# A change to a kernel

A Trainium2 kernel in Tile. Each change is traced through the code before it is run; then its result is given, and at the end why.

## The inputs

From the reference program:

~~~python
D_MODEL = 1024
BATCH = 1
SEQ = 1024
DEPTH = 1
N_META = 16
SSD_HEAD_DIM = 64
SSD_INNER = D_MODEL
SSD_HEADS = SSD_INNER // SSD_HEAD_DIM
SSD_GROUPS = 2
SSD_STATE = 128
SSD_CONV = 4
CHUNK = 128
SB_HEAD_DIM = 64
SB_WIDTH = D_MODEL
SB_HEADS = SB_WIDTH // SB_HEAD_DIM
Q_BLOCK = 128
MIX_WIDTH = SSD_INNER + SB_WIDTH
D_FF = 256 * ((8 * D_MODEL // 3 + 255) // 256)
FFN_CONV = 3
EPS = 1e-6
XBC_WIDTH = SSD_INNER + 2 * SSD_GROUPS * SSD_STATE
OFF_Z = 0
OFF_XBC = OFF_Z + SSD_INNER
OFF_DT = OFF_XBC + XBC_WIDTH
OFF_Q = OFF_DT + SSD_HEADS
OFF_K = OFF_Q + SB_WIDTH
OFF_V = OFF_K + SB_WIDTH
IN_COLS = OFF_V + SB_WIDTH
D_MIX = D_MODEL
NORM_EPS = 1e-6
GLA_HEADS = 4
GLA_DK = 64
GLA_DV = 128
GLA_KW = GLA_HEADS * GLA_DK
GLA_VW = GLA_HEADS * GLA_DV
GLA_GATE_RANK = 16
GLA_TAU = 16.0
GLA_CHUNK = 64
RWKV_HEAD = 64
RWKV_W = D_MIX - GLA_VW
RWKV_HEADS = RWKV_W // RWKV_HEAD
RWKV_DECAY_RANK = 64
RWKV_A_RANK = 64
RWKV_GN_EPS = 64e-5
GLA_IN = sum(GLA_SPLITS)
def setup_inputs(seed=0):
    out = dict(first_inputs(seed))
    for name, value in second_inputs(seed + 1).items():
        if name != "x":
            out[name + "_2"] = value
    return out
def setup_inputs(seed=0):
    import zlib
    import numpy as np
    out = dict(_drawn_inputs(seed))
    spreads = {}
    factors = {'ssd_conv_b': 5.757,
     'ffn_conv_b': 8.0,
     'gla_gate_bias_2': 5.15,
     'gla_norm_w_2': 4.399,
     'rwkv_w_up_2': 5.16,
     'rwkv_a0_2': 6.796,
     'rwkv_k_k_2': 15.944,
     'rwkv_k_a_2': 3.761,
     'rwkv_ln_w_2': 4.801,
     'rwkv_ln_b_2': 22.3}
    for name, (base, spread) in spreads.items():
        noise = np.random.default_rng([zlib.crc32(name.encode()), seed]).standard_normal(out[name].shape)
        drawn = base * np.exp(spread * noise) if base else spread * noise
        out[name] = __import__('jax').numpy.asarray(drawn.astype(out[name].dtype))
    for name, factor in factors.items():
        out[name] = (out[name] * factor).astype(out[name].dtype)
    return out
~~~

## The kernel

This version passes the check below. Parts that the changes do not touch are left out, as marked.

~~~python
from contextlib import ExitStack
import numpy as np
import concourse.bass as bass
import concourse.tile as tile
from concourse import mybir
F32 = mybir.dt.float32
F32R = mybir.dt.float32r
AF = mybir.ActivationFunctionType
ALU = mybir.AluOpType
PSUM = bass.MemoryType.PSUM
D = 1024
SEQ = 1024
META = 16
L = META + SEQ
SKIP = 14
NY = L - SKIP
KD = 8
NT = 9
TW = 114
T0 = 128
GW = 342
FF = 2816
KF = FF // 128
EPS = 1e-6
TOFF = [0] + [T0 + TW * i for i in range(NT - 1)]
TLEN = [T0] + [TW] * (NT - 1)
PIECES = [(0, 356), (356, 342), (698, 342)]
C_XBC, C_DT, C_Q, C_K, C_V = 1024, 2560, 2576, 3600, 4624
VECS = {}
NVEC = 0
def _vec(name, n):
    global NVEC
    VECS[name] = (NVEC, n)
    NVEC += n
for _n, _c in (
    ("mix_pre_g", 8), ("ssd_norm_g", 8), ("sb_norm_g", 8), ("mix_post_g", 8),
    ("ffn_pre_g", 8), ("ffn_post_g", 8), ("norm_w_2", 8), ("final_norm_w_2", 8),
    ("conv_w0", 12), ("conv_w1", 12), ("conv_w2", 12), ("conv_w3", 12), ("conv_b", 12),
    ("ssd_d", 8),
    ("fconv_w0", 22), ("fconv_w1", 22), ("fconv_w2", 22), ("fconv_b", 22),
    ("mu", 13), ("w0", 4), ("a0", 4), ("k_k", 4), ("k_a", 4), ("r_k", 4),
    ("ln_w", 4), ("ln_b", 4), ("gla_b", 2), ("gla_g", 1),
):
    _vec(_n, _c)
W1_TILES = (
    [C_XBC + 1024 + 128 * i for i in range(4)]
    + [c for i in range(8) for c in (C_XBC + 128 * i, 128 * i)]
    + [c for i in range(8) for c in (C_Q + 128 * i, C_K + 128 * i, C_V + 128 * i)]
)
W1_BC = 0
W1_XZ = 4
W1_QKV = 20
L2_GQ, L2_GK, L2_GV, L2_GL, L2_GG, L2_R = 0, 256, 512, 1024, 1040, 1552
W2_TILES = (
    [L2_R + 1536]
    + [L2_R + 512 * j + 128 * i for i in range(4) for j in (1, 0, 2)]
    + [L2_R + 1664 + 128 * i for i in range(4)]
    + [L2_GQ + 128 * i for i in range(2)]
    + [L2_GK + 128 * i for i in range(2)]
    + [L2_GV + 128 * i for i in range(4)]
    + [L2_GG + 128 * i for i in range(4)]
)
class K:
    def __init__(self, ctx, tc, io, dump=None, stop=None):
        self.ctx, self.tc, self.nc, self.io = ctx, tc, tc.nc, io
        self.dump = dump or (lambda *a: None)
        self.stop = stop
        self.uid = 0
    def nm(self, s):
        self.uid += 1
        return f"{s}_{self.uid}"
    def t(self, pool, shape, tag, dt=F32, bufs=None):
        kw = {} if bufs is None else {"bufs": bufs}
        return pool.tile(list(shape), dt, tag=tag, name=self.nm(tag), **kw)
    def ps(self, tag):
        g = "mm" if tag == "mm" else "x"
        return self.pp.tile([128, 512], F32, tag=g, name=self.nm(tag), bufs=3 if g == "mm" else 5)
    def vec(self, name, i):
        return self.V[:, VECS[name][0] + i : VECS[name][0] + i + 1]
    def setup(self):
        ctx, tc, nc = self.ctx, self.tc, self.nc
        self.cp = ctx.enter_context(tc.tile_pool(name="cp", bufs=1))
        self.wp = ctx.enter_context(tc.tile_pool(name="wp", bufs=2))
        self.apool = ctx.enter_context(tc.tile_pool(name="ap", bufs=1))
        self.pp = ctx.enter_context(tc.tile_pool(name="pp", bufs=1, space=PSUM))
        self.dr = ctx.enter_context(tc.tile_pool(name="dr", bufs=1, space=bass.MemoryType.DRAM))
        c = self.cp
        self.V = self.t(c, [128, NVEC], "V")
        nc.sync.dma_start(out=self.V, in_=self.io["vec"])
        self.ident = self.t(c, [128, 128], "ident")
        nc.gpsimd.memset(self.ident, 0.0)
        nc.gpsimd.affine_select(
            out=self.ident, in_=self.ident, compare_op=ALU.not_equal, fill=1.0, base=0,
            pattern=[[-1, 128]], channel_multiplier=1,
        )
        self.ones = self.t(c, [128, 128], "ones")
        nc.vector.memset(self.ones, 1.0)
        self.tri = self.t(c, [128, 128], "tri")
        nc.gpsimd.affine_select(
            out=self.tri, in_=self.ones, compare_op=ALU.is_ge, fill=0.0, base=0,
            pattern=[[1, 128]], channel_multiplier=-1,
        )
    def split(self, hi, lo, src):
        self.nc.scalar.activation(hi, src, AF.Copy)
        self.nc.vector.tensor_tensor(lo, src, hi.bitcast(F32), ALU.subtract)
    def weight(self, src, m=128):
        nc = self.nc
        raw = self.t(self.wp, [128, KD, m], "wraw")
        nc.sync.dma_start(out=raw, in_=src)
        hi = self.t(self.wp, [128, KD, m], "whi", F32R)
        lo = self.t(self.wp, [128, KD, m], "wlo", F32R)
        self.split(hi, lo, raw)
        return hi, lo
    def mm3(self, out, w, xh, xl, cols, first=True, last=True):
        nc = self.nc
        wh, wl = w
        nk = wh.shape[1]
        for k in range(nk):
            nc.tensor.matmul(out, wh[:, k, :], xh[:, k, cols], start=first and k == 0, stop=False)
            nc.tensor.matmul(out, wh[:, k, :], xl[:, k, cols], start=False, stop=False)
            nc.tensor.matmul(out, wl[:, k, :], xh[:, k, cols], start=False, stop=last and k == nk - 1)
    def project_g(self, w, pieces, evac, m=128):
        for i, (off, n) in enumerate(pieces):
            ps = self.ps("mm")
            self.mm3(ps[:m, :n], w, self.ah, self.al, slice(off, off + n))
            evac(i, ps[:m, :n])
            yield
    def project(self, w, pieces, evac, m=128):
        for _ in self.project_g(w, pieces, evac, m):
            pass
    @staticmethod
    def weave(main, fill, rate):
        due = 0.0
        for _ in main:
            due += rate
            while due >= 1.0:
                due -= 1.0
                next(fill, None)
        for _ in fill:
            pass
    def rinv_c(self, pool, acc, nt, w, width, tag="ri_s"):
        nc = self.nc
        ps = self.ps("tr")
        for i in range(nt):
            nc.tensor.matmul(ps[:w, i : i + 1], acc[:, i * w : (i + 1) * w], self.ones[:, 0:1], start=True, stop=True)
        s = self.t(pool, [128, 16], tag)
        v = self.t(self.cp, [128, 16], "ri_v")
        a = self.t(self.cp, [128, 16], "ri_a")
        v, s, a = (x[:w, :nt] for x in (v, s, a))
        nc.vector.tensor_scalar(v, ps[:w, :nt], 1.0 / width, EPS, ALU.mult, ALU.add)
        self.rsqrt(s, v, a)
        return s
    def rinv_b(self, pool, s):
        nc = self.nc
        w, nt = s.shape
        R = self.t(pool, [128, nt * w], "ri_R")
        per = 512 // w
        for j in range(0, nt, per):
            n = min(per, nt - j)
            pr = self.ps("tr")
            for i in range(n):
                nc.tensor.matmul(
                    pr[:, i * w : (i + 1) * w], s[:, j + i : j + i + 1].to_broadcast([w, 128]),
                    self.ident[:w, :w], start=True, stop=True,
                )
            nc.scalar.activation(R[:, j * w : (j + n) * w], pr[:, : n * w], AF.Copy)
        return R
    def rinv(self, pool, acc, nt, w, width):
        return self.rinv_b(pool, self.rinv_c(self.cp, acc, nt, w, width))
    def sumsq(self, pool, acc, src, first):
        nc = self.nc
        if first:
            nc.scalar.activation(acc, src, AF.Square)
        else:
            sq = self.t(pool, list(acc.shape), "sq")
            nc.scalar.activation(sq, src, AF.Square)
            nc.vector.tensor_tensor(acc, acc, sq, ALU.add)
    def acts(self):
        self.ah = self.t(self.apool, [128, KD, L], "ah", F32R)
        self.al = self.t(self.apool, [128, KD, L], "al", F32R)
    def normalise(self, pool, k, src, g, R, n):
        nc = self.nc
        xn = self.t(pool, [128, n], "xn", bufs=2)
        nc.vector.scalar_tensor_tensor(xn, src, g, R, ALU.mult, ALU.mult)
        self.split(self.ah[:, k, :n], self.al[:, k, :n], xn)
    def norm_in(self):
        nc = self.nc
        with self.tc.tile_pool(name="n0", bufs=1) as p:
            xT = self.t(p, [128, KD, L], "xT")
            acc = self.t(p, [128, L], "acc")
            for k in range(KD):
                nc.sync.dma_start(out=xT[:, k, :], in_=self.io["xT"][k])
                self.sumsq(p, acc, xT[:, k, :], k == 0)
            R = self.rinv(p, acc, 10, 104, D)
            self.acts()
            for k in range(KD):
                self.normalise(p, k, xT[:, k, :], self.vec("mix_pre_g", k), R, L)
    def ssd(self):
        nc, tc = self.nc, self.tc
        with ExitStack() as st:
            p1 = st.enter_context(tc.tile_pool(name="s1", bufs=1))
            p = st.enter_context(tc.tile_pool(name="s2", bufs=1))
            ident = self.ident
            dtb = self.t(p1, [16, 1], "dtb")
            nc.sync.dma_start(out=dtb, in_=self.io["dt_bias"])
# ... lines 206 to 212 left out
            def ev_dt(i, ps):
                o, n = PIECES[i]
                nc.scalar.activation(dtf[:, o : o + n], ps, AF.Identity, bias=dtb)
            self.project(wdt, PIECES, ev_dt, m=16)
            dt = self.t(p1, [128, NT, 16], "dt")
            pt = self.ps("tr")
            for c in range(NT):
                nc.tensor.transpose(pt[: TLEN[c], 16 * c : 16 * c + 16], dtf[:, TOFF[c] : TOFF[c] + TLEN[c]], ident[:16, :16])
            xb = self.t(p1, [128, NT, 16], "xb")
            nc.gpsimd.memset(xb, 0.0)
            nc.vector.tensor_copy(xb[:, 0, :], pt[:, 0:16])
            nc.vector.tensor_copy(xb[:TW, 1:, :], pt[:TW, 16 : 16 * NT].rearrange("p (c h) -> p c h", h=16))
            self.softplus(p1, dt, xb, [128, NT, 16])
            self.dump("dt", dt)
            adt = self.t(p1, [128, NT, 16], "adt")
            nc.vector.tensor_tensor(adt, dt, negA[:, None, :].to_broadcast([128, NT, 16]), ALU.mult)
            acs = self.t(p1, [128, NT, 16], "acs")
            nc.gpsimd.memset(acs, 0.0)
            pa = self.ps("tr")
            pe = self.ps("tr")
            for c in range(NT):
# ... lines 234 to 248 left out
                ph = self.ps("tr")
# ... lines 250 to 269 left out
                def ev(i, ps):
                    o, n = PIECES[i]
                    nc.scalar.activation(u[:, 3 + o : 3 + o + n], ps, AF.Copy)
# ... lines 273 to 279 left out
            def bc(g):
                Bf = self.t(p, [128, L], "xf", bufs=2)
                yield from conv_tile(8 + g, Bf)
                C = self.t(p1, [128, L], f"C{g}")
# ... lines 284 to 288 left out
                for cs in ((0,), (1, 2, 3, 4), (5, 6, 7, 8)):
                    pt = self.ps("tr")
                    pc = self.ps("sc")
                    n = TLEN[cs[0]]
                    lo = SKIP if cs[0] == 0 else 0
                    for i, c in enumerate(cs):
                        o = TOFF[c]
                        nc.tensor.transpose(pt[:n, 128 * i : 128 * i + 128], Bf[:, o : o + n], ident)
                        nc.tensor.matmul(pc[:n, TW * i : TW * i + TW], Bf[:, o : o + n], C[:, o + lo : o + n], start=True, stop=True)
                    m = len(cs)
                    nc.scalar.activation(bt[:n, cs[0] : cs[0] + m, :], pt[:n, : 128 * m], AF.Copy)
                    nc.vector.tensor_tensor(
                        cb[:n, cs[0] : cs[0] + m, :], pc[:n, : TW * m].rearrange("p (c l) -> p c l", l=TW),
                        self.tri[:n, None, lo:n].to_broadcast([n, m, TW]), ALU.mult,
                    )
                    yield
                Btok.append(bt)
                CBm.append(cb)
            ssq = self.t(p1, [128, NY], "ssq")
            xz = {}
            def proj_xz(hp):
                xf = self.t(p, [128, L], "xf", bufs=2)
                sz = self.t(p, [128, NY], "sz", bufs=2)
                xz[hp] = xf, sz
                yield from conv_tile(hp, xf)
                wz = self.weight(self.io["w_in"][W1_XZ + 2 * hp + 1])
                yield from self.project_g(
                    wz, [(SKIP + GW * i, GW) for i in range(3)],
                    lambda i, ps: nc.scalar.activation(sz[:, GW * i : GW * i + GW], ps, AF.Silu),
                )
            def process(hp):
                g = hp // 4
                xf, sz = xz[hp]
                xd = self.t(p, [128, NT, 128], "xdt", bufs=1)
                xs = self.t(p, [128, NT, 128], "xds", bufs=1)
                for cs in ((0,), (1, 2, 3, 4), (5, 6, 7, 8)):
                    pt = self.ps("tr")
                    n = TLEN[cs[0]]
                    m = len(cs)
                    for i, c in enumerate(cs):
                        nc.tensor.transpose(pt[:n, 128 * i : 128 * i + 128], xf[:, TOFF[c] : TOFF[c] + n], ident)
                    for dst, src, sc in ((xd, pt[:n, : 128 * m].rearrange("p (c h d) -> p c h d", h=2, d=64), dt),
                                         (xs, None, dec)):
                        dv = dst[:n, cs[0] : cs[0] + m, :].rearrange("p c (h d) -> p c h d", h=2)
                        if src is None:
                            src = xd[:n, cs[0] : cs[0] + m, :].rearrange("p c (h d) -> p c h d", h=2)
                        s4 = sc[:n, cs[0] : cs[0] + m, 2 * hp : 2 * hp + 2, None].to_broadcast([n, m, 2, 64])
                        (nc.vector if dst is xd else nc.gpsimd).tensor_tensor(dv, src, s4, ALU.mult)
                    yield
                prev = self.t(p, [128, NT, 128], "prev", bufs=1)
                for c in range(NT - 1):
                    n = TLEN[c]
                    pst = self.ps("tr")
                    nc.tensor.matmul(pst[:, :128], Btok[g][:n, c, :], xs[:n, c, :], start=True, stop=True)
                    if c == 0:
                        nc.vector.tensor_copy(prev[:, 1, :], pst[:, :128])
                    else:
                        for h in range(2):
                            nc.vector.scalar_tensor_tensor(
                                prev[:, c + 1, 64 * h : 64 * h + 64], prev[:, c, 64 * h : 64 * h + 64],
                                cd[:, c, 2 * hp + h : 2 * hp + h + 1], pst[:, 64 * h : 64 * h + 64], ALU.mult, ALU.add,
                            )
                    if c % 2:
                        yield
                yg = self.t(p, [128, NY], "yg", bufs=2)
                for gi in range(3):
                    py = self.ps("pv")
                    for h in range(2):
                        hh = 2 * hp + h
                        l0 = SKIP + GW * gi
                        pb = self.ps("sc")
                        nc.tensor.matmul(
                            pb[:, :GW], sel[:, hh : hh + 1].to_broadcast([48, 128]), acsT[:, l0 : l0 + GW],
                            start=True, stop=True,
                        )
                        ea = self.t(p, [128, GW], "ea", bufs=2)
                        nc.scalar.activation(ea, pb[:, :GW], AF.Exp)
                        E = self.t(p, [128, GW], "E", bufs=2)
                        for i in range(3):
                            nc.vector.tensor_scalar(
                                E[:, TW * i : TW * i + TW], pb[:, TW * i : TW * i + TW],
                                acs[:, 3 * gi + i, hh : hh + 1], 0.0, ALU.subtract, ALU.min,
                            )
                        nc.scalar.activation(E, E, AF.Exp)
                        nc.vector.tensor_tensor(E, E, CBm[g][:, 3 * gi : 3 * gi + 3, :].rearrange("p c l -> p (c l)"), ALU.mult)
                        nc.vector.tensor_tensor(ea, ea, Cf[g][:, l0 : l0 + GW], ALU.mult)
                        for i in range(3):
                            c = 3 * gi + i
                            n = TLEN[c]
                            o = py[64 * h : 64 * h + 64, TW * i : TW * i + TW]
                            nc.tensor.matmul(o, xd[:n, c, 64 * h : 64 * h + 64], E[:n, TW * i : TW * i + TW], start=True, stop=c == 0)
                            if c:
                                nc.tensor.matmul(o, prev[:, c, 64 * h : 64 * h + 64], ea[:, TW * i : TW * i + TW], start=False, stop=True)
                        yield
                    ys = yg[:, GW * gi : GW * gi + GW]
                    nc.vector.scalar_tensor_tensor(
                        ys, xf[:, SKIP + GW * gi : SKIP + GW * gi + GW], self.vec("ssd_d", hp), py[:, :GW], ALU.mult, ALU.add
                    )
                    nc.vector.tensor_tensor(ys, ys, sz[:, GW * gi : GW * gi + GW], ALU.mult)
                self.sumsq(p, ssq, yg, hp == 0)
                nc.sync.dma_start(out=self.d_yg[hp], in_=yg)
                self.dump(f"yg{hp}", yg)
                yield
            for g in range(2):
                for _ in bc(g):
                    pass
            for _ in proj_xz(0):
                pass
            for hp in range(8):
                self.weave(process(hp), proj_xz(hp + 1) if hp < 7 else iter(()), 6 / 14)
            self.r_ssd = self.rinv_c(self.cp, ssq, NT, TW, D, "r_ssd")
    def attention(self):
        nc, tc = self.nc, self.tc
        with ExitStack() as st:
            p1 = st.enter_context(tc.tile_pool(name="t1", bufs=1))
            p = st.enter_context(tc.tile_pool(name="t2", bufs=1))
            ident = self.ident
            zero = self.t(p1, [128, 1], "zero")
            nc.gpsimd.memset(zero, 0.0)
            ssq = self.t(p1, [128, NY], "ssq")
            qkv = {}
            def proj(hp):
                s2 = {}
                qkv[hp] = s2
                for a, nmx in enumerate("qk"):
                    w = self.weight(self.io["w_in"][W1_QKV + 3 * hp + a])
                    hi = self.t(p, [128, L], nmx + "h", F32R, bufs=2 if nmx == "q" else 1)
                    lo = self.t(p, [128, L], nmx + "l", F32R, bufs=2 if nmx == "k" else 1)
                    def ev(i, ps):
                        o, n = PIECES[i]
                        self.split(hi[:, o : o + n], lo[:, o : o + n], ps)
                    yield from self.project_g(w, PIECES, ev)
                    second = lo if nmx == "q" else hi
                    for b in range(2):
                        s = self.t(p, [128, L], f"s{nmx}{b}", F32R, bufs=2)
                        for half, src in ((0, hi), (1, second)):
                            nc.sync.dma_start(
                                out=s[64 * half : 64 * half + 64, :].bitcast(F32), in_=src[64 * b : 64 * b + 64, :].bitcast(F32)
                            )
                        s2[nmx, b] = s
                    s2[nmx] = hi, lo
                w = self.weight(self.io["w_in"][W1_QKV + 3 * hp + 2])
                vf = self.t(p, [128, L], "vf")
                s2["v"] = vf
                def evv(i, ps):
                    o, n = PIECES[i]
                    nc.scalar.activation(vf[:, o : o + n], ps, AF.Copy)
                yield from self.project_g(w, PIECES, evv)
            def attend(hp):
                s2 = qkv[hp]
                vf = s2["v"]
                v2 = self.t(p, [128, NT, 2, 128], "v2", F32R, bufs=1)
                for cs in ((0,), (1, 2, 3, 4), (5, 6, 7, 8)):
                    pt = self.ps("tr")
                    n, m = TLEN[cs[0]], len(cs)
                    for i, c in enumerate(cs):
                        nc.tensor.transpose(pt[:n, 128 * i : 128 * i + 128], vf[:, TOFF[c] : TOFF[c] + n], ident)
                    src = pt[:n, : 128 * m].rearrange("p (c h d) -> p c h d", h=2, d=64)
                    self.split(v2[:n, cs[0] : cs[0] + m, :, 0:64], v2[:n, cs[0] : cs[0] + m, :, 64:128], src)
                yield
                o = self.t(p, [128, NY], "o", bufs=1)
                for b in range(2):
                    for g in range(3):
                        bts = []
                        for i in range(3 * g, 3 * g + 3):
                            W = T0 + TW * i
                            qc = slice(SKIP + TW * i, SKIP + TW * i + TW)
                            kp = self.t(p, [TW, L + 1], "kp", bufs=3)
                            bt = self.t(p, [TW, W], "bt", bufs=4)
                            nc.gpsimd.memset(kp[:, W : W + 1], 1.0)
                            npc = -(-W // 512)
                            step = -(-W // (2 * npc)) * 2
                            for c0 in range(0, W, step):
                                n = min(step, W - c0)
                                ps = self.ps("sc")
                                kc = slice(c0, c0 + n)
                                nc.tensor.matmul(ps[:TW, :n], s2["q", b][:, qc], s2["k", b][:, kc], start=True, stop=False)
                                nc.tensor.matmul(
                                    ps[:TW, :n], s2["q"][0][64 * b : 64 * b + 64, qc], s2["k"][1][64 * b : 64 * b + 64, kc],
                                    start=False, stop=True,
                                )
                                nc.scalar.activation(kp[:, kc], ps[:TW, :n], AF.Sigmoid, scale=-0.125)
                                nc.scalar.activation(bt[:, kc], ps[:TW, :n], AF.Sigmoid, scale=0.125)
                            dn = TLEN[i]
                            for x, fill in ((kp, 1.0), (bt, 0.0)):
                                nc.gpsimd.affine_select(
                                    out=x[:, W - dn : W], in_=x[:, W - dn : W], compare_op=ALU.is_gt, fill=fill,
                                    base=SKIP if i == 0 else 0, pattern=[[-1, dn]], channel_multiplier=1,
                                )
                            kr = kp[:, :W][:, ::-1]
                            nc.vector.tensor_tensor_scan(kr, kr, zero[:TW].to_broadcast([TW, W]), 1.0, ALU.mult, ALU.max)
                            nc.vector.tensor_tensor(bt, bt, kp[:, 1 : W + 1], ALU.mult)
                            bts.append(bt)
                            yield
                        pv = self.ps("pv")
                        nj = 3 * g + 3
                        for j in range(nj):
                            n = TLEN[j]
                            i0 = max(j, 3 * g) - 3 * g
                            pt = self.ps("tr")
                            for i in range(i0, 3):
                                nc.tensor.transpose(
                                    pt[:n, TW * i : TW * i + TW], bts[i][:, TOFF[j] : TOFF[j] + n], ident[:TW, :TW]
                                )
                            wh = self.t(p, [128, GW], "wh", F32R, bufs=2)
                            wl = self.t(p, [128, GW], "wl", F32R, bufs=2)
                            cs = slice(TW * i0, GW)
                            self.split(wh[:n, cs], wl[:n, cs], pt[:n, cs])
                            nc.tensor.matmul(pv[:, cs], v2[:n, j, b, :], wh[:n, cs], start=j == 0, stop=False)
                            nc.tensor.matmul(pv[:, cs], v2[:n, j, b, :], wl[:n, cs], start=False, stop=j == nj - 1)
                            if j % 3 == 2:
                                yield
                        tmp = self.t(p, [128, GW], "otmp", bufs=2)
                        rows = slice(64 * b, 64 * b + 64)
                        nc.scalar.activation(tmp[rows, :], pv[64:128, :GW], AF.Copy)
                        nc.vector.tensor_tensor(o[rows, GW * g : GW * g + GW], pv[0:64, :GW], tmp[rows, :], ALU.add)
                nc.sync.dma_start(out=self.d_o[hp], in_=o)
                self.dump(f"o{hp}", o)
                if hp == 0:
                    nc.scalar.activation(ssq, o, AF.Square)
                else:
                    sq = self.t(p, [128, L + 1], "kp", bufs=3)
                    nc.scalar.activation(sq[:, :NY], o, AF.Square)
                    nc.vector.tensor_tensor(ssq, ssq, sq[:, :NY], ALU.add)
                yield
            for _ in proj(0):
                pass
            for hp in range(8):
                self.weave(attend(hp), proj(hp + 1) if hp < 7 else iter(()), 9 / 32)
            self.r_sb = self.rinv_c(self.cp, ssq, NT, TW, D, "r_sb")
    def load_act(self, pool, src, n, tag="ld", bufs=2):
        x = self.t(pool, [128, n], tag, bufs=bufs)
        self.nc.sync.dma_start(out=x, in_=src)
        return x
    def residual(self, pool, mix, gname, Rm, res, n, skip, dst, gnext, nt, w):
        nc = self.nc
        acc = self.t(pool, [128, n], "racc")
        for m in range(8):
            x = self.load_act(pool, res(m), n, "res")
            nc.vector.scalar_tensor_tensor(mix[:, m, :], mix[:, m, :], self.vec(gname, m), Rm, ALU.mult, ALU.mult)
            nc.vector.tensor_tensor(mix[:, m, :], mix[:, m, :], x, ALU.add)
            self.sumsq(pool, acc, mix[:, m, :], m == 0)
            nc.sync.dma_start(out=dst[m], in_=mix[:, m, skip:])
        R = self.rinv(pool, acc, nt, w, D)
        self.acts()
        for k in range(KD):
            self.normalise(pool, k, mix[:, k, :], self.vec(gnext, k), R, n)
    def mix(self):
        nc, tc = self.nc, self.tc
        pieces = [(GW * i, GW) for i in range(3)]
        with tc.tile_pool(name="m1", bufs=1) as p:
            mix = self.t(p, [128, 8, NY], "mix")
            ssq = self.t(p, [128, NY], "ssq_mix")
            for half, (src, rc, g) in enumerate(((self.d_yg, self.r_ssd, "ssd_norm_g"), (self.d_o, self.r_sb, "sb_norm_g"))):
                R = self.rinv_b(p, rc)
                self.acts()
                for k in range(KD):
                    x = self.load_act(p, src[k], NY)
                    self.normalise(p, k, x, self.vec(g, k), R, NY)
                for m in range(8):
                    w = self.weight(self.io["w_out"][half, m])
                    def ev(i, ps):
                        d = mix[:, m, GW * i : GW * i + GW]
                        if half == 0:
                            nc.scalar.activation(d, ps, AF.Copy)
                        else:
                            nc.vector.tensor_tensor(d, ps, d, ALU.add)
                    self.project(w, pieces, ev)
                    if half:
                        self.sumsq(p, ssq, mix[:, m, :], m == 0)
            R = self.rinv(p, ssq, NT, TW, D)
            self.residual(p, mix, "mix_post_g", R, lambda m: self.io["xT"][m, :, SKIP:], NY, 2, self.d_h1, "ffn_pre_g", NT, TW)
            self.dump("h1", mix)
    def ffn(self):
        nc, tc = self.nc, self.tc
        p3 = [(GW * i, GW) for i in range(3)]
        p2 = [(512 * i, 512) for i in range(2)]
        off = NY - SEQ
        with ExitStack() as st:
            p = st.enter_context(tc.tile_pool(name="f1", bufs=1))
            f = self.t(p, [128, 8, SEQ], "f")
            ssq = self.t(p, [128, SEQ], "ssq_f")
            chunks = [range(0, 6), range(6, 12), range(12, 17), range(17, 22)]
            with tc.tile_pool(name="f2", bufs=1) as p_:
                for ci, ch in enumerate(chunks):
                    hid = []
                    for m in ch:
                        w = self.weight(self.io["w_up"][m])
                        u = self.t(p_, [128, NY], "gu", bufs=2)
                        self.project(w, p3, lambda i, ps: nc.scalar.activation(u[:, GW * i : GW * i + GW], ps, AF.Copy))
                        a = self.t(p_, [128, SEQ], "ga", bufs=2)
                        nc.scalar.activation(a, u[:, 2:], AF.Identity, scale=self.vec("fconv_w2", m), bias=self.vec("fconv_b", m))
                        for q in range(2):
                            nc.vector.scalar_tensor_tensor(a, u[:, q : q + SEQ], self.vec(f"fconv_w{q}", m), a, ALU.mult, ALU.add)
                        nc.scalar.activation(a, a, AF.Gelu_apprx_tanh)
                        w = self.weight(self.io["w_up"][KF + m])
                        hh = self.t(p_, [128, SEQ], "hh", F32R, bufs=6)
                        hl = self.t(p_, [128, SEQ], "hl", F32R, bufs=6)
                        def ev(i, ps):
                            s = slice(512 * i, 512 * i + 512)
                            nc.vector.tensor_tensor(a[:, s], a[:, s], ps, ALU.mult)
                            self.split(hh[:, s], hl[:, s], a[:, s])
                        self.project(w, [(off + o, n) for o, n in p2], ev)
                        hid.append((hh, hl))
                    nk = len(hid)
                    for m in range(8):
                        raw = self.t(self.wp, [128, nk, 128], "wraw")
                        nc.sync.dma_start(out=raw, in_=self.io["w_down"][m, :, ch[0] : ch[0] + nk, :])
                        wh = self.t(self.wp, [128, nk, 128], "whi", F32R)
                        wl = self.t(self.wp, [128, nk, 128], "wlo", F32R)
                        self.split(wh, wl, raw)
                        for i in range(2):
                            s = slice(512 * i, 512 * i + 512)
                            ps = self.ps("mm")
                            for k, (hh, hl) in enumerate(hid):
                                nc.tensor.matmul(ps, wh[:, k, :], hh[:, s], start=k == 0, stop=False)
                                nc.tensor.matmul(ps, wh[:, k, :], hl[:, s], start=False, stop=False)
                                nc.tensor.matmul(ps, wl[:, k, :], hh[:, s], start=False, stop=k == nk - 1)
                            if ci == 0:
                                nc.scalar.activation(f[:, m, s], ps, AF.Copy)
                            else:
                                nc.vector.tensor_tensor(f[:, m, s], ps, f[:, m, s], ALU.add)
                        if ci == len(chunks) - 1:
                            self.sumsq(p_, ssq, f[:, m, :], m == 0)
            self.dump("f", f)
            pr = st.enter_context(tc.tile_pool(name="f3", bufs=1))
            R = self.rinv(pr, ssq, 8, 128, D)
            self.residual(pr, f, "ffn_post_g", R, lambda m: self.d_h1[m], SEQ, 0, self.d_h2, "norm_w_2", 8, 128)
            self.dump("h2", f)
    def layer2(self):
        nc, tc = self.nc, self.tc
        p2 = [(512 * i, 512) for i in range(2)]
        ident = self.ident
        with ExitStack() as st:
            pc = st.enter_context(tc.tile_pool(name="l2c", bufs=1))
# ... lines 624 to 628 left out
            mu0 = VECS["mu"][0]
            nc.vector.tensor_scalar(omu, self.V[:, mu0 : mu0 + 13], -1.0, 1.0, ALU.mult, ALU.add)
            rst = self.t(pc, [128, 8, 64], "rst")
            nc.gpsimd.memset(rst, 1.0)
# ... lines 633 to 637 left out
            id2 = self.t(pc, [128, 64], "id2")
            nc.gpsimd.tensor_copy(id2[0:64, :], ident[0:64, 0:64])
            nc.gpsimd.tensor_copy(id2[64:128, :], ident[64:128, 64:128])
            msk = self.t(pc, [128, 128], "msk")
            for r in range(2):
                rows = slice(64 * r, 64 * r + 64)
                nc.gpsimd.tensor_copy(msk[rows, 0:64], self.tri[rows, 64 * r : 64 * r + 64])
                nc.gpsimd.tensor_tensor(msk[rows, 64:128], msk[rows, 0:64], id2[rows, :], ALU.subtract)
# ... lines 646 to 648 left out
            with tc.tile_pool(name="rw", bufs=1) as p:
                self.rwkv(p)
                w = self.weight(self.io["w_glr"], 16)
                def evg(i, ps):
                    x = self.t(p, [128, 512], "fill", bufs=2)
                    nc.scalar.activation(x[:16], ps, AF.Copy)
                    nc.sync.dma_start(out=self.d_glr[:, 512 * i : 512 * i + 512], in_=x[:16])
                self.project(w, p2, evg, m=16)
            if self.stop == "rwkv":
                return
            with tc.tile_pool(name="gl", bufs=1) as p:
                self.gla(p)
# ... lines 661 to 667 left out
        with tc.tile_pool(name="fin", bufs=1) as p:
# ... lines 669 to 677 left out
                def ev(i, ps):
                    s = slice(512 * i, 512 * i + 512)
                    nc.vector.tensor_tensor(x3[:, m, s], ps, x[:, s], ALU.add)
                self.project(w, p2, ev)
                self.sumsq(p, acc, x3[:, m, :], m == 0)
            R = self.rinv(p, acc, 8, 128, D)
# ... lines 684 to 687 left out
    def shifted(self, p, ti, mi, tag, bufs=1):
        nc = self.nc
        w = self.weight(self.io["w_in2"][ti])
        u = self.t(p, [128, 1 + SEQ], tag, bufs=bufs)
        nc.gpsimd.memset(u[:, 0:1], 0.0)
        self.project(
            w, [(512 * i, 512) for i in range(2)],
            lambda i, ps: nc.scalar.activation(u[:, 1 + 512 * i : 513 + 512 * i], ps, AF.Copy),
        )
        return u
    def mixed(self, p, u, mi, dst, o, n):
        nc = self.nc
        t = self.t(p, [128, n], "mxt", bufs=2)
        nc.scalar.activation(t, u[:, 1 + o : 1 + o + n], AF.Copy, scale=self.l2["omu"][:, mi : mi + 1])
        src = u[:, o : o + n]
        if len(dst.shape) == 3:
            c = dst.shape[1]
            src = src.rearrange("p (c t) -> p c t", c=c)
            t = t.rearrange("p (c t) -> p c t", c=c)
        nc.vector.scalar_tensor_tensor(dst, src, self.vec("mu", mi), t, ALU.mult, ALU.add)
    def filler(self, p, ti, k, fn=AF.Copy):
        nc = self.nc
        w = self.weight(self.io["w_in2"][ti])
        def ev(i, ps):
            x = self.t(p, [128, 512], "fill", bufs=2)
            nc.scalar.activation(x, ps, fn)
            nc.sync.dma_start(out=self.d_g[k][:, 512 * i : 512 * i + 512], in_=x)
        self.project(w, [(512 * i, 512) for i in range(2)], ev)
    def rwkv(self, p):
# ... lines 717 to 724 left out
        for pr in range(4):
            us = [self.shifted(p, 1 + 3 * pr + j, 0, t) for j, t in enumerate(("uk", "ur", "uv"))]
            M = self.t(p, [128, 64], "M", bufs=2)
            nc.gpsimd.memset(M, 0.0)
            for hf in range(2):
                M = self.rwkv_job(p, pr, hf, wa, us, M)
            for _ in range((2, 3, 4, 7)[pr]):
                self.filler(p, *fill.pop(0))
    def rwkv_job(self, p, pr, hf, wa, us, M):
        nc = self.nc
        L2 = self.l2
        ident, rst, bo, id2, msk, wua = self.ident, L2["rst"], L2["bo"], L2["id2"], L2["msk"], L2["wua"]
        NU, NCH, HT = 16, 8, 512
        T = lambda shape, tag, bufs=1: self.t(p, shape, tag, bufs=bufs)
# ... lines 739 to 745 left out
            ps = self.ps("sc")
# ... lines 747 to 755 left out
        nc.scalar.activation(Di, c3(lw), AF.Exp, scale=-1.0)
        DC = T([128, NCH, 1], "DC", 2)
        nc.gpsimd.tensor_copy(DC, D65[:, :, 64:65])
        RPV = T([128, NCH, 256], "RPV", 2)
        QC = T([128, NCH, 128], "QC")
# ... lines 761 to 764 left out
        sq = T([128, HT], "mxt", 2)
        nc.scalar.activation(sq, k0, AF.Square, scale=self.vec("k_k", pr))
        pn = self.ps("tr")
# ... lines 768 to 772 left out
        pk = self.ps("tr")
# ... lines 774 to 791 left out
        SB = T([128, NU, 128], "SB", 2)
        AB = T([128, NU, 64], "AB")
        PBV = T([128, NU, 128], "PBV")
        for q in range(0, NU, 4):
            ps = self.ps("sc")
# ... lines 797 to 804 left out
        XA = T([128, 32, 32], "XA")
# ... lines 806 to 816 left out
        pbn = self.ps("sc")
# ... lines 818 to 821 left out
            pa = self.ps("tr")
            pb = self.ps("tr")
# ... lines 824 to 831 left out
            ps = self.ps("sc")
# ... lines 833 to 835 left out
        XT = T([128, 8, 32], "XT")
# ... lines 837 to 848 left out
        TT = T([64, NU, 64], "TT")
        TZ = XA[0:64, 0:NU, :]
# ... lines 851 to 857 left out
        ps = self.ps("sc")
# ... lines 859 to 861 left out
        ps = self.ps("sc")
# ... lines 863 to 865 left out
        W = T([64, NU, 64], "W")
        for q in range(0, NU, 8):
            ps = self.ps("sc")
# ... lines 869 to 879 left out
        RG = RPV
        for q in range(0, NCH, 4):
            ps = self.ps("sc")
# ... lines 883 to 888 left out
        Y = T([128, 4, 128], "Y")
        for c in range(NCH):
            Mn = T([128, 64], "M", 2)
            for b in range(2):
                ps = self.ps("sc")
# ... lines 894 to 899 left out
            M = Mn
# ... lines 901 to 911 left out
        pt = self.ps("tr")
# ... lines 913 to 915 left out
        nc.scalar.activation(yf, pt, AF.Identity, scale=self.vec("ln_w", pr), bias=self.vec("ln_b", pr))
# ... lines 917 to 919 left out
    def rsqrt(self, s, v, a):
        nc = self.nc
        nc.scalar.activation(s, v, AF.Sqrt)
        nc.vector.reciprocal(s, s)
        nc.vector.tensor_tensor(a, s, s, ALU.mult)
        nc.vector.tensor_tensor(a, a, v, ALU.mult)
        nc.vector.tensor_scalar(a, a, -0.5, 1.5, ALU.mult, ALU.add)
        nc.vector.tensor_tensor(s, s, a, ALU.mult)
    def gla(self, p):
        nc = self.nc
        L2 = self.l2
        ident, rst, gup = self.ident, L2["rst"], L2["gup"]
        T = lambda shape, tag, bufs=1: self.t(p, shape, tag, bufs=bufs)
        glr = T([16, SEQ], "glr")
        nc.sync.dma_start(out=glr, in_=self.d_glr)
        def proj(ti, tag, fn=AF.Copy, bufs=2):
            return self.load_act(p, self.d_g[ti - 17], SEQ, tag, bufs)
        for pr in range(2):
# ... lines 938 to 941 left out
                ps = self.ps("sc")
# ... lines 943 to 977 left out
                    pt = self.ps("tr")
# ... lines 979 to 984 left out
                    pt = self.ps("tr")
# ... lines 986 to 989 left out
            S = T([128, 16, 128], "S")
# ... lines 991 to 994 left out
                    ps = self.ps("tr" if b else "sc")
# ... lines 996 to 999 left out
            ST = T([128, 16, 64], "ST")
            for b in range(2):
# ... lines 1002 to 1004 left out
                    ps = self.ps("sc")
# ... lines 1006 to 1012 left out
                    po = self.ps("pv")
# ... lines 1014 to 1021 left out
                R = self.rinv(p, sq, 8, 128, 128)
# ... lines 1023 to 1028 left out
    def softplus(self, pool, out, x, shape):
        nc = self.nc
        e = self.t(pool, shape, "sp_e")
        u = self.t(pool, shape, "sp_u")
        nc.scalar.activation(e, x, AF.Abs)
        nc.scalar.activation(e, e, AF.Exp, scale=-1.0)
        nc.vector.tensor_scalar(u, e, 1.0, None, ALU.add)
        nc.vector.scalar_tensor_tensor(e, u, 1.0, e, ALU.subtract, ALU.subtract)
        nc.scalar.activation(u, u, AF.Ln)
        nc.vector.tensor_tensor(u, u, e, ALU.subtract)
        nc.vector.scalar_tensor_tensor(out, x, 0.0, u, ALU.max, ALU.add)
# ... lines 1040 to 1059 left out
def tiles_of(w, cols):
    k = w.shape[0] // 128
    return np.ascontiguousarray(
        np.stack([w[:, c : c + 128].reshape(k, 128, 128).transpose(1, 0, 2) for c in cols])
    )
def cols_of(v):
    return v.reshape(-1, 128).T
# ... lines 1067 to 1106 left out
def build(arrays, make_dump=None, stop=None):
    import concourse.bacc as bacc
    nc = bacc.Bacc("TRN2", target_bir_lowering=False, num_devices=1)
    io = {n: nc.dram_tensor("in_" + n, list(v.shape), F32, kind="ExternalInput").ap() for n, v in arrays.items()}
    io["out"] = nc.dram_tensor("out_0", [KD, 128, SEQ], F32, kind="ExternalOutput").ap()
    with tile.TileContext(nc, schedule_with_timeline_sim=True) as tc, ExitStack() as ctx:
        k = K(ctx, tc, io, dump=make_dump(nc, tc) if make_dump else None, stop=stop)
        k.run()
    return nc
def kernel(**inputs):
    from concourse.bass_utils import run_bass_kernel_spmd
    arrays = host({n: np.asarray(v) for n, v in inputs.items()})
    nc = build(arrays)
    r = run_bass_kernel_spmd(nc, [{"in_" + n: v for n, v in arrays.items()}], core_ids=[0])
    o = np.asarray(r.results[0]["out_0"])
    return np.ascontiguousarray(o.reshape(D, SEQ).T)[None]
~~~

## The check

Each version is built for the chip and then run in the instruction-level simulator with its race detector on. The run must end, and the outputs must be finite and agree with the reference within bounds. A version can fail by a data race, a semaphore race, a deadlock, NaN or inf, wrong values, a read of memory that it has not written, or a refusal by the build. The simulator fills memory that was never written with NaN and refuses most reads of bytes that still belong to an earlier tile. Tile gives a tile its slot at its first write; tiles of one tag take their slots in the order in which the code first writes them, while other ready work may be reordered; a deadlock over slots is found when the kernel is built.

## Change 1, to the kernel above

~~~diff
--- before.py
+++ after.py
@@ -74,7 +74,7 @@
         return pool.tile(list(shape), dt, tag=tag, name=self.nm(tag), **kw)
     def ps(self, tag):
         g = "mm" if tag == "mm" else "x"
-        return self.pp.tile([128, 512], F32, tag=g, name=self.nm(tag), bufs=3 if g == "mm" else 5)
+        return self.pp.tile([128, 512], F32, tag=g, name=self.nm(tag), bufs=2 if g == "mm" else 6)
     def vec(self, name, i):
         return self.V[:, VECS[name][0] + i : VECS[name][0] + i + 1]
     def setup(self):
@@ -447,74 +447,90 @@
                     self.split(v2[:n, cs[0] : cs[0] + m, :, 0:64], v2[:n, cs[0] : cs[0] + m, :, 64:128], src)
                 yield
                 o = self.t(p, [128, NY], "o", bufs=1)
-                for b in range(2):
-                    for g in range(3):
-                        bts = []
-                        for i in range(3 * g, 3 * g + 3):
-                            W = T0 + TW * i
-                            qc = slice(SKIP + TW * i, SKIP + TW * i + TW)
-                            kp = self.t(p, [TW, L + 1], "kp", bufs=3)
-                            bt = self.t(p, [TW, W], "bt", bufs=4)
+                units = [(b, g, q) for g in range(3) for q in range(g, -1, -1) for b in range(2)]
+                held, pvs, carry = {}, {}, {}
+                def soft(u):
+                    b, g, q = u
+                    bts = []
+                    for i in range(3 * g, 3 * g + 3):
+                        j1 = min(i, 3 * q + 2)
+                        c0 = TOFF[3 * q]
+                        W = TOFF[j1] + TLEN[j1] - c0
+                        qc = slice(SKIP + TW * i, SKIP + TW * i + TW)
+                        kc = slice(c0, c0 + W)
+                        kp = self.t(p, [TW, 357], "kp", bufs=9)
+                        bt = self.t(p, [TW, 356], "bt", bufs=9)
+                        if q == g:
                             nc.gpsimd.memset(kp[:, W : W + 1], 1.0)
-                            npc = -(-W // 512)
-                            step = -(-W // (2 * npc)) * 2
-                            for c0 in range(0, W, step):
-                                n = min(step, W - c0)
-                                ps = self.ps("sc")
-                                kc = slice(c0, c0 + n)
-                                nc.tensor.matmul(ps[:TW, :n], s2["q", b][:, qc], s2["k", b][:, kc], start=True, stop=False)
-                                nc.tensor.matmul(
-                                    ps[:TW, :n], s2["q"][0][64 * b : 64 * b + 64, qc], s2["k"][1][64 * b : 64 * b + 64, kc],
-                                    start=False, stop=True,
-                                )
-                                nc.scalar.activation(kp[:, kc], ps[:TW, :n], AF.Sigmoid, scale=-0.125)
-                                nc.scalar.activation(bt[:, kc], ps[:TW, :n], AF.Sigmoid, scale=0.125)
+                        else:
+                            nc.vector.tensor_copy(kp[:, W : W + 1], carry[b, i][:, 0:1])
+                        ps = self.ps("sc")
+                        nc.tensor.matmul(ps[:TW, :W], s2["q", b][:, qc], s2["k", b][:, kc], start=True, stop=False)
+                        nc.tensor.matmul(
+                            ps[:TW, :W], s2["q"][0][64 * b : 64 * b + 64, qc], s2["k"][1][64 * b : 64 * b + 64, kc],
+                            start=False, stop=True,
+                        )
+                        nc.scalar.activation(kp[:, :W], ps[:TW, :W], AF.Sigmoid, scale=-0.125)
+                        nc.scalar.activation(bt[:, :W], ps[:TW, :W], AF.Sigmoid, scale=0.125)
+                        if q == g:
                             dn = TLEN[i]
                             for x, fill in ((kp, 1.0), (bt, 0.0)):
                                 nc.gpsimd.affine_select(
                                     out=x[:, W - dn : W], in_=x[:, W - dn : W], compare_op=ALU.is_gt, fill=fill,
                                     base=SKIP if i == 0 else 0, pattern=[[-1, dn]], channel_multiplier=1,
                                 )
-                            kr = kp[:, :W][:, ::-1]
-                            nc.vector.tensor_tensor_scan(kr, kr, zero[:TW].to_broadcast([TW, W]), 1.0, ALU.mult, ALU.max)
-                            nc.vector.tensor_tensor(bt, bt, kp[:, 1 : W + 1], ALU.mult)
-                            bts.append(bt)
-                            yield
-                        pv = self.ps("pv")
-                        nj = 3 * g + 3
-                        for j in range(nj):
-                            n = TLEN[j]
-                            i0 = max(j, 3 * g) - 3 * g
-                            pt = self.ps("tr")
-                            for i in range(i0, 3):
-                                nc.tensor.transpose(
-                                    pt[:n, TW * i : TW * i + TW], bts[i][:, TOFF[j] : TOFF[j] + n], ident[:TW, :TW]
-                                )
-                            wh = self.t(p, [128, GW], "wh", F32R, bufs=2)
-                            wl = self.t(p, [128, GW], "wl", F32R, bufs=2)
-                            cs = slice(TW * i0, GW)
-                            self.split(wh[:n, cs], wl[:n, cs], pt[:n, cs])
-                            nc.tensor.matmul(pv[:, cs], v2[:n, j, b, :], wh[:n, cs], start=j == 0, stop=False)
-                            nc.tensor.matmul(pv[:, cs], v2[:n, j, b, :], wl[:n, cs], start=False, stop=j == nj - 1)
-                            if j % 3 == 2:
-                                yield
+                        kr = kp[:, :W][:, ::-1]
+                        nc.vector.tensor_tensor_scan(
+                            kr, kr, zero[:TW].to_broadcast([TW, W]), kp[:, W : W + 1], ALU.mult, ALU.max
+                        )
+                        nc.vector.tensor_tensor(bt[:, :W], bt[:, :W], kp[:, 1 : W + 1], ALU.mult)
+                        carry[b, i] = kp
+                        bts.append(bt)
+                        yield
+                    held[u] = bts
+                def value(u):
+                    b, g, q = u
+                    bts = held.pop(u)
+                    if q == g:
+                        pvs[b] = self.ps("pv")
+                    pv = pvs[b]
+                    for j in range(3 * q + 2, 3 * q - 1, -1) if q < g else range(3 * q, 3 * q + 3):
+                        n = TLEN[j]
+                        i0 = max(j, 3 * g) - 3 * g
+                        pt = self.ps("tr")
+                        kc = slice(TOFF[j] - TOFF[3 * q], TOFF[j] - TOFF[3 * q] + n)
+                        for i in range(i0, 3):
+                            nc.tensor.transpose(pt[:n, TW * i : TW * i + TW], bts[i][:, kc], ident[:TW, :TW])
+                        wh = self.t(p, [128, GW], "wh", F32R, bufs=3)
+                        wl = self.t(p, [128, GW], "wl", F32R, bufs=3)
+                        cs = slice(TW * i0, GW)
+                        self.split(wh[:n, cs], wl[:n, cs], pt[:n, cs])
+                        last = q == 0 and j == (0 if g else 2)
+                        nc.tensor.matmul(pv[:, cs], v2[:n, j, b, :], wh[:n, cs], start=j == 3 * g, stop=False)
+                        nc.tensor.matmul(pv[:, cs], v2[:n, j, b, :], wl[:n, cs], start=False, stop=last)
+                        yield
+                    if q == 0:
                         tmp = self.t(p, [128, GW], "otmp", bufs=2)
                         rows = slice(64 * b, 64 * b + 64)
                         nc.scalar.activation(tmp[rows, :], pv[64:128, :GW], AF.Copy)
                         nc.vector.tensor_tensor(o[rows, GW * g : GW * g + GW], pv[0:64, :GW], tmp[rows, :], ALU.add)
+                for n, u in enumerate(units):
+                    yield from soft(u)
+                    if n:
+                        yield from value(units[n - 1])
+                yield from value(units[-1])
                 nc.sync.dma_start(out=self.d_o[hp], in_=o)
                 self.dump(f"o{hp}", o)
                 if hp == 0:
                     nc.scalar.activation(ssq, o, AF.Square)
                 else:
-                    sq = self.t(p, [128, L + 1], "kp", bufs=3)
-                    nc.scalar.activation(sq[:, :NY], o, AF.Square)
-                    nc.vector.tensor_tensor(ssq, ssq, sq[:, :NY], ALU.add)
+                    nc.scalar.activation(o, o, AF.Square)
+                    nc.vector.tensor_tensor(ssq, ssq, o, ALU.add)
                 yield
             for _ in proj(0):
                 pass
             for hp in range(8):
-                self.weave(attend(hp), proj(hp + 1) if hp < 7 else iter(()), 9 / 32)
+                self.weave(attend(hp), proj(hp + 1) if hp < 7 else iter(()), 9 / 74)
             self.r_sb = self.rinv_c(self.cp, ssq, NT, TW, D, "r_sb")
     def load_act(self, pool, src, n, tag="ld", bufs=2):
         x = self.t(pool, [128, n], tag, bufs=bufs)
~~~

### Trace

1. Hunks in order.
 - `ps`: tag `mm` goes from 3 to 2 PSUM slots, tag `x` from 5 to 6, kernel-wide.
 - `attend`: one pass over all keys per query tile becomes units `(b, g, q)`, where q names a group of three key chunks. The score is one `ps("sc")` of width W, `kp` becomes [114, 357] with 9 slots and `bt` [114, 356] with 9.
 - The scan starts from `kp[:, W : W + 1]`, copied from `carry[b, i][:, 0:1]` when q < g.
 - `value` accumulates into `pvs[b]` over several units; `wh`/`wl` go to 3 slots.
 - The square is written over `o`, and the weave rate becomes 9/74.

2. PSUM total. 2 + 6 = 8 tiles of [128, 512] fp32, one 2 KiB bank each; the Trainium skill gives 8 banks per partition, so it fits exactly. Does any code need three `mm` tiles at once? `project_g` allocates one, runs `mm3`, evacuates and yields. In `ffn` the down projection likewise writes one and evacuates it before the next. The weave has one projecting generator at a time. Two slots suffice. `conv_tile` is partly left out; no `mm` request is printed for it.

3. Unit order. `units` is (0,0,0),(1,0,0); (0,1,1),(1,1,1),(0,1,0),(1,1,0); (0,2,2),(1,2,2),(0,2,1),(1,2,1),(0,2,0),(1,2,0): 12. The driver emits soft(u0), soft(u1), value(u0), soft(u2), value(u1), and so on, ending with value(u11). Each `held[u]` is stored at the end of soft, before its `held.pop(u)`.

4. Widths. TOFF[0], [3], [6] are 0, 356, 698.
 - q == g == 0: W = 128, 242, 356. q == g == 1: j1 = 3, 4, 5, so W = 470 - 356 = 114, then 228, 342. g = 2 gives 114, 228, 342 too.
 - q < g: q = 0 gives 356, q = 1 gives 342.
 
 The largest `kp` index is column 356 of 357; `bt` needs 356 of 356. The score needs 356 of 512 columns. All widths and starting columns are even, as the old `step` kept them for the F32R matmuls. Every index is in bounds.

5. Does the mask still fall on the diagonal? It is applied only for q == g, where the last chunk in W is chunk i, so `W - dn` is TOFF[i] - TOFF[3g]. For i = 0, base 14 admits keys below query 14 + p; for others base 0. Lower groups are wholly in the past. Same mask as before.

6. Is the suffix product correct across units? For q == g, column W is memset to 1.0 and the reversed scan starts from it. After the scan, column 0 is the product over all keys from the group's start upward. For q < g that value is copied to column W. `bt` then multiplies by `kp[:, 1 : W + 1]`: the last key gets the carry, which is the product over all later keys. For (0,2,0), the carry is from (0,2,1), which started from (0,2,2). Key (b, i) fixes g, so no carry from another g is read. Correct in value.

7. Is the new initial operand legal? It is a [114, 1] fp32 SBUF operand at partition 0, as are both tensor inputs. The Trainium skill names a pointer scalar among the inputs of `tensor_tensor_scan`, and its start-quadrant rule is satisfied. The written columns 0..W-1 do not include W. The scalar's writer is the memset or the `tensor_copy`; a same-engine read after write needs a wait, and Tile derives it from tracked tile accesses. No unordered read found.

8. `kp` slots: unit n creates tiles 3n..3n+2. With 9 slots it is enough that units up to n - 3 are released. The final read of a carry made in n - 3 is at n - 1 at the latest, because the next q of the same b is two units on. At n = 4, unit 2's carry is read while units 2, 3, 4 hold nine tiles; unit 1 is done. No wait points forward.

9. `bt` slots: during soft(n), value(n - 2) has already been emitted. Only n - 1 and n are live, six tiles of nine. At hp change, value(u11) precedes the next soft. No cycle.

10. `x` slots: both `pvs[0]` and `pvs[1]` live across units. After value(1, g, 0) both are drained, and the next g's first pv comes only after that. So two of six are pinned, and four serve `sc` and `tr`, each released by its own sigmoids or split. Is pinning itself a rotation problem? The slots come from a free pool, and nothing in the code makes pv's turn recur; of this tag, a pv's own matmuls need the `sc` tiles behind their `bts` and the `pt` tiles, whose writes precede them. Progress is always possible.

11. Accumulation. For q == g, j runs 3g, 3g+1, 3g+2; `start=j == 3g` comes first with i0 = 0, hence all 342 columns. Then columns 114:342 and 228:342 accumulate. For q < g, j runs downward, i0 = 0, start False, all columns. Middle trip (1,2,1): j = 5, 4, 3. Last: q = 0, j = 2, 1, 0 with `last` at 0; for g = 0, j = 2 is last. The skill says a start clears the whole bank's bits over the written quadrants; pv tiles are in separate banks, so interleaving b = 0 and b = 1 clears nothing of the other.

12. Reads in `value`. For q == g, chunk j uses bts[i] with i at least i0, and bts[i] has W reaching chunk 3g+i, so `kc` is written. For j = 2 of q = 0, kc = 242:356, the end of a 356-wide `bt`. `pt`, `wh`, `wl` are read only in `[:n, cs]`, exactly what was written.

13. Output. At q == 0 each (b, g) writes its 64 rows and 342 columns: six writes cover `o`. The DMA reads `o`, then Square overwrites it; Tile orders the write behind the DMA's read. `ssq` gets the squares. The old borrowed `kp` tile is gone entirely.

14. Weave. Yields: 1 + 36 + 36 + 1 = 74; proj has 9, and any rounding remainder is drained. Its one-slot `vf` waits only for the transposes at the head of attend.

15. Space: old kp and bt take 3·4164 + 4·4160 = 29132 bytes; new 9·1428 + 9·1424 = 25668, plus 2·1368 for `wh`/`wl`, 28404. It shrinks slightly, padding aside.

16. Weighing: no fault was followed to a failure. The riskiest new access is the carry read through `carry[b, i][:, 0:1]`, closed by `bufs=9` against a two-unit distance. The remaining doubt is the scan with a tensor initial. The forecast is a pass.

Verdict before the run: it passes the check (chance of passing: 90 in 100).

### Result

The version passed the check.

## Why change 1 passed

A near version deadlocked:

~~~text
DeadlockException: Deadlock detected!
Tile kp_655_4214 (needed by I-4216, InstTensorCopy from kernel.py::466) is waiting for a slot of tag 'kp' of pool 't2' (bufs=6); all of that tag's slots are held by kp_615_4044, kp_618_4058, kp_621_4072, kp_635_4117, kp_639_4158, kp_642_4172.
Tile sc_680_4312 (needed by I-4313, InstMatmult from kernel.py::468) is waiting for a slot of tag 'x' of pool 'pp' (bufs=6); all of that tag's slots are held by pv_645_4186, pv_665_4271, sc_657_4217, sc_660_4227, sc_663_4237, sc_677_4302.
[cut]
~~~

From that version to this one:

~~~diff
--- before.py
+++ after.py
@@ -459,5 +459,5 @@
                         qc = slice(SKIP + TW * i, SKIP + TW * i + TW)
                         kc = slice(c0, c0 + W)
-                        kp = self.t(p, [TW, 357], "kp", bufs=6)
+                        kp = self.t(p, [TW, 357], "kp", bufs=9)
                         bt = self.t(p, [TW, 356], "bt", bufs=9)
                         if q == g:
~~~

The riskiest place is the carry. For q < g the first write of a new `kp` is `nc.vector.tensor_copy(kp[:, W : W + 1], carry[b, i][:, 0:1])`, so the new tile must get its slot while the old tile still awaits that copy's read. The units alternate b, so the carry is two units old, and each unit makes three `kp` tiles: six older tiles, the carry's own among them, can be held ahead of the new one. The rule: a slot is taken at the first write, by the task's account of Tile, and freed only after the tile's last access, here a read.

With `bufs=6`, that copy needs a slot while all six are held. The message shows it: `kp_655_4214`, needed by `I-4216`, an `InstTensorCopy`, waits on `kp_615`, `kp_618`, `kp_621` (likely unit n - 2) and `kp_635`, `kp_639`, `kp_642` (unit n - 1). The oldest is likely freed only by the waiting copy itself, a cycle. The `x` tag's shortage, with two `pv` and four `sc` tiles, likely follows, since the sigmoids behind those `sc` tiles write `kp`.

With `bufs=9` the whole of unit n fits beside n - 1 and n - 2; the last read of a tile of n - 3 is at n - 1 at the latest. By this count seven would already break the cycle (not run).

On a chip. No chip run of this version is shown, and a pass in the simulator leaves that open.

The trace in hindsight. The forecast was right, and step 8 decided it: nine tiles for units n - 2, n - 1 and n, with the copy as the carry's reader. Step 16 named the same access and `bufs=9`. Recounted: 12 units, three `kp` tiles each, carry distance two; 74 yields; widths up to 356; 28404 bytes against 29132.

The pass settles, for the simulator, the doubt of step 16 about the scan with a tensor initial, and, at the build, the two held `pv` tiles of step 10. Step 2 rested partly on the left-out lines of `conv_tile`.

To carry over. When a tile's first write reads an older tile of the same tag, count the older one, the new one, and the tiles of that tag first written between them whose own last read can come only after this write: the tag needs at least that many slots, or the write waits for a slot that only it or work behind it can free.
